# A change to a kernel

A Trainium2 kernel in raw Bass. Each change is traced through the code before it is run; then its result is given, and at the end why.

## The inputs

From the reference program:

~~~python
D_MODEL = 1024
BATCH = 1
SEQ = 128
DEPTH = 2
DEC_BATCH = 1
DEC_SEQ = 128
PAST_LEN = 128
GRID_W = 64
H_M = 4
DH_M = 128
H_R = 4
DH_R = 128
W_M = H_M * DH_M
W_R = H_R * DH_R
N_GATES = 4 * H_M
D_IN = 4 * W_M + N_GATES + 4 * W_R
SPLITS = [W_M, 2 * W_M, 3 * W_M, 4 * W_M, 4 * W_M + N_GATES,
          4 * W_M + N_GATES + W_R, 4 * W_M + N_GATES + 2 * W_R, 4 * W_M + N_GATES + 3 * W_R]
CHUNK = 128
D_FF = 2816
N_EXPERTS = 8
TOP_K = 2
N_DENSE = (DEPTH + 1) // 2
N_MOE = DEPTH // 2
ROPE_BASE = 10000.0
EPS = 1e-6
kernel_name = 'hybrid_mlstm_retention_diffusion_step'
~~~

The reference program's inputs, by name, type and shape:

~~~text
x_prompt: float32 [1, 128, 1024]
x_sample: float32 [1, 128, 1024]
state_mlstm_C: float32 [1, 2, 2, 4, 128, 128]
state_mlstm_n: float32 [1, 2, 2, 4, 128]
state_mlstm_m: float32 [1, 2, 2, 4]
state_ret_S: float32 [1, 2, 2, 4, 128, 128]
c: float32 [1, 1024]
c_ctx: float32 [1024]
norm1_g: float32 [2, 1024]
norm2_g: float32 [2, 1024]
norm_f_g: float32 [1024]
w_ada: float32 [2, 1024, 6144]
b_ada: float32 [2, 6144]
w_in: float32 [2, 1024, 4112]
b_gates: float32 [2, 16]
ret_decay_logit: float32 [2, 2, 4]
mlstm_norm_g: float32 [2, 512]
ret_norm_g: float32 [2, 512]
w_out: float32 [2, 1024, 1024]
ffn_w_gate: float32 [1, 1024, 2816]
ffn_w_up: float32 [1, 1024, 2816]
ffn_w_down: float32 [1, 2816, 1024]
moe_w_router: float32 [1, 1024, 8]
moe_w_gate: float32 [1, 8, 1024, 2816]
moe_w_up: float32 [1, 8, 1024, 2816]
moe_w_down: float32 [1, 8, 2816, 1024]
~~~

## The kernel

This version passes the check below. Parts that the changes do not touch are left out, as marked.

~~~python
from contextlib import ExitStack
import numpy as np
import concourse.bass as bass
from concourse import mybir
ALU = mybir.AluOpType
ACT = mybir.ActivationFunctionType
F32 = mybir.dt.float32
F32R = mybir.dt.float32r
BF16 = mybir.dt.bfloat16
I32 = mybir.dt.int32
U32 = mybir.dt.uint32
AX_X = mybir.AxisListType.X
P = 128
S = 2
D = 1024
KT = D // P
DEPTH = 2
H = 4
WH = H * P
GATES = 4 * H
D_IN = 8 * WH + GATES
QM, KM, VM, OM, GT, QR, KR, VR, GR = (0, WH, 2 * WH, 3 * WH, 4 * WH, 4 * WH + GATES, 5 * WH + GATES,
# ... lines 23 to 25 left out
NE = 8
EPS = 1e-6
GRID_W = 64
SCALE = float(P) ** -0.5
BLK = 512
# ... lines 31 to 42 left out
PT_AFTER, GATHER_AFTER = 48, 55
Y_AT, SCATTER_AFTER = 3, (8, 12)
C_ID, C_TRIF, C_TRIB, C_RELP, C_RELM, C_ONES, C_IOTA = (P * n for n in range(7))
# ... lines 46 to 52 stand in the diff
    t = np.zeros((P, C_ALL), np.float32)
    t[:, C_ID:C_ID + P] = row == col
    t[:, C_TRIF:C_TRIF + P] = row <= col
    t[:, C_TRIB:C_TRIB + P] = row >= col
    t[:, C_RELP:C_RELP + P] = np.maximum(col - row, 0)
    t[:, C_RELM:C_RELM + P] = np.maximum(row - col, 0)
    t[:, C_ONES:C_ONES + P] = 1
# ... lines 60 to 62 left out
    for a, pos in enumerate((np.arange(P) // GRID_W, np.arange(P) % GRID_W)):
        ang = (pos.astype(np.float32)[:, None] * freqs).astype(np.float64)
        t[:, C_COS + a * half:C_COS + (a + 1) * half] = np.cos(ang)
        t[:, C_SIN + a * half:C_SIN + (a + 1) * half] = np.sin(ang)
    t[:, C_POS + 0] = i + 1
# ... lines 68 to 73 stand in the diff
        self.sem = sem
        self.value = {(n, None): k + 1 for k, n in enumerate(first)}
        for l in range(DEPTH):
            base = len(self.value)
            self.value |= {(n, l): base + k + 1 for k, n in enumerate(layer(l))}
        base = len(self.value)
        self.value |= {(n, None): base + k + 1 for k, n in enumerate(last)}
        self.at = 0
    def done(self, ins, name, l=None):
        self.at += 1
        assert self.value[(name, l)] == self.at, (name, l, self.at)
        ins.then_inc(self.sem, 1)
    def wait(self, eng, name, l=None):
        eng.wait_ge(self.sem, self.value[(name, l)])
# ... lines 88 to 105 stand in the diff
    units = []
    def ada(l, *steps):
        tiles = sum(ADA_FILL.get((step, l), 0) for step in steps)
        assert tiles % 4 == 0
        units.extend(left.pop(0) for _ in range(tiles // 4))
    ada(0, "first")
    for l in range(DEPTH):
        ada(l, "xt1")
        units += [("gates", l, 0, 0, [KT * GATES])]
# ... lines 115 to 121 stand in the diff
                ada(l, f"ffn{u}")
            ada(l, "x2")
    assert not left
    return units
def bass_hybrid_backbone(nc, a, o):
    ctx = ExitStack()
    with ctx:
# ... lines 129 to 131 left out
        def sem(name):
            return ctx.enter_context(nc.semaphore(name))
# ... lines 134 to 142 left out
        ET = at("ET", r, [P, 2, H, P])
        ysq = at("ysq", r, [P, 2 * H, P])
        ST = at("ST", r + 4096, [P, 2, H, P])
        upd = at("upd", r + 4096, [P, 2, BLK])
        QT = at("QT", r + 8192, [P, H, P])
# ... lines 148 to 154 left out
        DS = at("DS", r + 24576, [P, H, P])
        TR = at("TR", r + 26624, [P, H, P])
# ... lines 157 to 171 left out
        yh = at("yh", m, [P, D], F32R)
# ... lines 173 to 202 left out
        def small(name, shape, dt=F32):
            n = int(np.prod(shape[1:])) * (2 if dt == BF16 else 4)
            t = at(name, small_at[0], shape, dt)
            small_at[0] += -(-n // 32) * 32
            return t
        cst = small("cst", [P, C_ALL])
        identb = small("identb", [P, P], BF16)
        negm = small("negm", [P, 2, P], BF16)
        modc = [small(f"modc{l}", [P, 48, S]) for l in range(DEPTH)]
        colsA = small("colsA", [P, 96])
        colsB = small("colsB", [P, 80])
        csil = small("csil", [P, 16])
        cond = small("cond", [P, KT, 2 * ADA_W - S])
# ... lines 216 to 219 left out
        rlg = small("rlg", [P, DEPTH, 2 * H])
# ... lines 221 to 234 left out
        em = small("em", [P, 2, S, H])
        wi = small("wi", [P, 2, H])
        dm = small("dm", [P, 2, H])
        MR = small("MR", [2 * H, 2, P])
        nMR = small("nMR", [2 * H, 2, P])
        den = small("den", [P, 2, H])
# ... lines 241 to 248 stand in the diff
        rs = small("rs", [P, S, 8])
        rs2 = small("rs2", [P, S, 8])
        lg = small("lg", [P, S, NE])
# ... lines 252 to 257 left out
        nb = small("nb", [P, NE])
# ... lines 259 to 273 left out
        def bank(n):
            return pb[:, n, :]
        def tiles(n):
            return pb[:, n, :].rearrange("p (t c) -> p t c", c=P)
        raw_ld = [sem(f"raw_ld{n}") for n in range(RAW)]
        moe_ld = [sem(f"moe_ld{n}") for n in range(RAW)]
        hi_done, lo_done, w_used = sem("hi_done"), sem("lo_done"), sem("w_used")
        cond_ld, m0r_ld = sem("cond_ld"), sem("m0r_ld")
        small_ld, state_ld, gfin_ld = sem("small_ld"), sem("state_ld"), sem("gfin_ld")
        ada_sum, ada_rows, ada_turned, ada_cols = (sem(f"ada_{n}") for n in ("sum", "rows", "turned", "cols"))
        in_evA, in_evD = sem("in_evA"), sem("in_evD")
        ffn_silu, ffn_prod = sem("ffn_silu"), sem("ffn_prod")
        ffn_tr, ffn_hTh, ffn_hTl = (sem(n) for n in ("ffn_tr", "ffn_hTh", "ffn_hTl"))
        job_silu, job_prod = sem("job_silu"), sem("job_prod")
        job_tr, job_hTh, job_hTl = (sem(n) for n in ("job_tr", "job_hTh", "job_hTl"))
        sel_ready, ptr_mm, pt_ready = sem("sel_ready"), sem("ptr_mm"), sem("pt_ready")
        sel_step, key_step = sem("sel_step"), sem("key_step")
        gath_mm, xh_ready, xl_ready = sem("gath_mm"), sem("xh_ready"), sem("xl_ready")
        yh_ready, yl_ready, scat_mm, acc_done = sem("yh_ready"), sem("yl_ready"), sem("scat_mm"), sem("acc_done")
        dve_chain, act_chain = sem("dve_chain"), sem("act_chain")
# ... lines 294 to 310 stand in the diff
        units = static_units()
        n_static_halves = sum(len(u[-1]) for u in units)
        halves = []
        for n, u in enumerate(units):
            for k, size in enumerate(u[-1]):
                halves.append((n, k * HALF, size))
        halves_before = [sum(len(u[-1]) for u in units[:n]) for n in range(len(units) + 1)]
        def through(kind, l, b):
            return halves_before[1 + max(n for n, u in enumerate(units) if u[:3] == (kind, l, b))]
        ffn_first = halves_before[min(n for n, u in enumerate(units) if u[0] == "ffn")]
# ... lines 321 to 345 left out
        def _(sp):
# ... lines 347 to 359 left out
            def wait_used(n):
                if units[n][0] == "ada":
                    sp.wait_ge(ada_sum, sum(u[0] == "ada" for u in units[:n + 1]))
                else:
                    sp.wait_ge(lo_done, halves_before[n + 1])
            for n, unit in enumerate(units):
# ... lines 366 to 371 left out
                if kind == "gates":
                    if l > 0:
                        pe_st.wait(sp, "o1", l - 1)
# ... lines 375 to 399 left out
            pe_st.wait(sp, "gb2", 1)
# ... lines 401 to 410 left out
        def _(pool):
            dve_st.wait(pool, "prep")
# ... lines 413 to 416 left out
            for l in range(DEPTH):
# ... lines 418 to 420 left out
                act_st.wait(pool, "stc", l)
# ... lines 422 to 424 left out
                dve_st.wait(pool, "nr", l)
                pool.dma_start(o["new_n"][0, l].rearrange("d h p -> (d h) p"), nrow[:, :]).then_inc(n_out, 16)
                act_st.wait(pool, "rstc", l)
# ... lines 428 to 431 left out
        def _(act):
            chain = [0]
            pos = [0]
            def link(ins):
                chain[0] += 1
                ins.then_inc(act_chain, 1)
                act.wait_ge(act_chain, chain[0])
            def copy(out, in_, scale=1.0):
                return nc.scalar.activation(out, in_, ACT.Copy, scale=scale)
            def split(n=1):
                for _ in range(n):
                    q = pos[0]
                    u, off, size = halves[q]
                    if off == 0:
                        act.wait_ge(raw_ld[u % RAW], 16 * (u // RAW + 1))
                    if q >= HLS:
                        act.wait_ge(w_used, q - HLS + 1)
                    copy(hi[q % HLS][:, 0:size], raw[u % RAW][:, off:off + size]).then_inc(hi_done, 1)
                    pos[0] += 1
            def rsqrt(src, n, name, l=None):
                link(nc.scalar.activation(ln_v[:, :, 0:n], src, ACT.Ln))
                act_st.done(nc.scalar.activation(rs[:, :, 0:n], ln_v[:, :, 0:n], ACT.Exp, scale=-0.5), name, l)
            def norm_sums(name, step, l=None, l_step=None):
                for s in range(S):
                    if step:
                        dve_st.wait(act, step + "a" * (1 - s), l_step)
# ... lines 458 to 464 stand in the diff
            def norm(k, l):
                dve_st.wait(act, f"v{k}", l)
                rsqrt(ss[:, :, 0:1], 1, f"rs{k}", l)
                dve_st.wait(act, f"rf{k}", l)
                act_st.done(copy(N1[:, 1, :], x[:, 1, :], rs[:, 1, 0:1]), f"xn{k}", l)
                ada_rows_out(3 * l + (0 if k == 1 else 2))
# ... lines 471 to 473 left out
                for t in range(KT):
                    ins = nc.scalar.activation(N2[:, 1, t, :], tiles(2 + t // 4)[:, t % 4, :], ACT.Identity,
                                               scale=scol[:, t, 1:2], bias=modc[l][:, shift + t, 1:2])
# ... lines 477 to 486 left out
            def gate_rows(name, l, dst=n1_tiles):
                for s, step in enumerate((name + "a", name)):
                    pe_st.wait(act, step, l)
# ... lines 490 to 492 left out
            def ffn_act(split_half, pace, ns, i, first, silu, hTh, sems):
                silu_sem, prod, tr, hTh_sem = sems
                lag, t_after = pace
                def do_silu(j):
                    w = BLK if j < 5 else F - 5 * BLK
                    act.wait_ge(w_used, i * HALVES_FFN + (first + GATE_END[j] + 1))
# ... lines 499 to 503 left out
                def do_hT(j):
                    nt = 4 if j < 5 else 2
                    for s in range(ns):
                        act.wait_ge(tr, i * (6 * ns) + (ns * j + s + 1))
                        copy(hTh[:, 4 * j:4 * j + nt, s, :], tiles(4 + s)[:, 0:nt, :]).then_inc(hTh_sem, 1)
# ... lines 509 to 529 left out
            dve_st.wait(act, "rnab")
            link(nc.scalar.activation(rtmp[:, :, :], rtmp[:, :, :], ACT.Exp))
            act_st.done(nc.scalar.activation(rtmp[:, :, :], rtmp[:, :, :], ACT.Ln, bias=1.0), "rlp")
            dve_st.wait(act, "rarg")
            act_st.done(nc.scalar.activation(dqk[:, :, :, :], dqk[:, :, :, :], ACT.Exp), "rdec")
            for l in range(DEPTH):
# ... lines 536 to 539 left out
                split(3)
                dve_st.wait(act, "gates", l)
                link(nc.scalar.activation(nab[:, :, :], nab[:, :, :], ACT.Exp))
                act_st.done(nc.scalar.activation(lp[:, :, :], nab[:, :, :], ACT.Ln, bias=1.0), "gate_e", l)
                def block_out(b):
                    act.wait_ge(w_used, through("in", l, b))
                    c = b * BLK + (GATES if b >= 4 else 0)
                    copy(p[:, 0, c:c + BLK], bank(b % 2 * 2)).then_inc(in_evA, 1)
                for b in range(8):
                    if b:
# ... lines 550 to 569 stand in the diff
                    pe_st.wait(act, f"mb{s}", l)
                    if s:
                        dve_st.wait(act, "vw", l)
                    for d in range(2):
                        for h in range(H):
# ... lines 575 to 580 stand in the diff
                            act.wait_ge(st_out, 16 * 4 * l)
                        for d in range(2):
                            ins = copy(STC[:, d, :, :], tiles(d))
                        act_st.done(ins, "stc", l)
                    pe_st.wait(act, f"qkr{s}", l)
                    act_st.done(copy(KTt[:, :, :], tiles(3)), f"ktr{s}", l)
                    if s == 0:
                        pe_st.wait(act, "rst", l)
                        act.wait_ge(st_out, 16 * (4 * l + 2))
# ... lines 590 to 606 stand in the diff
                    gate_rows("gb2", l)
                    ffn_act(lambda h: split(1), PACE_DENSE, S, 0, ffn_first, silu_d, hTh_d,
                            (ffn_silu, ffn_prod, ffn_tr, ffn_hTh))
            pe_st.wait(act, "nat", 1)
            for s in range(S):
# ... lines 612 to 617 stand in the diff
                act.wait_ge(gath_mm, n + 1)
                for k in range(2):
                    copy(XTh[0][:, 4 * k:4 * k + 4, :], tiles(6 + k)).then_inc(xh_ready, 1)
            def y_hi(n):
                act.wait_ge(w_used, n * HALVES_FFN + n_static_halves)
                act.wait_ge(pt_ready, n)
                for c in range(2):
                    copy(yh[:, c * BLK:(c + 1) * BLK], bank(2 + c), gs[:, 0:1]).then_inc(yh_ready, 1)
# ... lines 626 to 649 left out
        def _(dve):
# ... lines 651 to 653 left out
            def link(ins):
                chain[0] += 1
                ins.then_inc(dve_chain, 1)
                dve.wait_ge(dve_chain, chain[0])
            def split(n=1):
                for _ in range(n):
                    q = pos[0]
                    u, off, size = halves[q]
                    dve.wait_ge(hi_done, q + 1)
                    v.tensor_tensor(lo[q % HLS][:, 0:size], raw[u % RAW][:, off:off + size],
                                    hi[q % HLS][:, 0:size].bitcast(F32), ALU.subtract).then_inc(lo_done, 1)
                    pos[0] += 1
# ... lines 666 to 676 left out
            def negative_abs(out, z):
                return v.scalar_tensor_tensor(out=out, in0=z, scalar=-1.0, in1=z, op0=ALU.mult, op1=ALU.min)
            def log_sigmoid(out, z, softplus):
                return v.scalar_tensor_tensor(out=out, in0=z, scalar=0.0, in1=softplus, op0=ALU.min,
                                              op1=ALU.subtract)
            def mean(n, width, name, l=None):
                dve_st.done(v.tensor_scalar(ss[:, :, 0:n], ss[:, :, 0:n], 1.0 / width, EPS, ALU.mult, ALU.add),
# ... lines 684 to 695 stand in the diff
                mean(1, D, f"v{k}", l)
                act_st.wait(dve, f"rs{k}", l)
                refine(1, f"rf{k}", l)
                dve_st.done(v.tensor_scalar(N1[:, 0, :], x[:, 0, :], rs[:, 0, 0:1], None, ALU.mult), f"xn{k}", l)
                batch = 3 * l + (0 if k == 1 else 2)
                modulation(batch)
                dve.wait_ge(ada_cols, batch + 1)
# ... lines 703 to 715 left out
                if (k, l) != (2, 1):
                    for s, step in enumerate((f"xh{k}a", f"xh{k}")):
                        act_st.wait(dve, step, l)
# ... lines 719 to 729 left out
            def ffn_dve(split_half, pace, ns, i, first, silu, act_t, hTh, hTl, sems):
                silu_sem, prod, tr, hTh_sem, hTl_sem = sems
                lag, t_after = pace
                def do_prod(j):
                    w = BLK if j < 5 else F - 5 * BLK
                    for s in range(ns):
                        dve.wait_ge(silu_sem, i * (6 * ns) + (ns * j + s + 1))
                        dve.wait_ge(w_used, i * HALVES_FFN + (first + UP_END[j] + 1))
# ... lines 738 to 758 left out
            v.tensor_scalar(negm[:, 0, :], trif, 1.0, BIG, ALU.subtract, ALU.mult)
            v.tensor_scalar(negm[:, 1, :], trib, 1.0, BIG, ALU.subtract, ALU.mult)
            dve_st.done(v.memset(m0r[:, :, :], 0.0), "prep")
            pe_st.wait(dve, "cols")
# ... lines 763 to 771 stand in the diff
            link(log_sigmoid(rlg[:, :, :], retl[:, :, :], rtmp[:, :, :]))
            for d in range(4):
                ins = v.tensor_scalar(dqk[:, :, d, :], rlg[:, :, d % 2 * H:(d % 2 + 1) * H],
                                      cst[:, C_POS + d:C_POS + d + 1], None, ALU.mult)
            dve_st.done(ins, "rarg")
            for l in range(DEPTH):
                norm(1, l)
                split(3)
# ... lines 780 to 785 left out
                def block_out(b):
                    dve.wait_ge(w_used, through("in", l, b))
                    c = b * BLK + (GATES if b >= 4 else 0)
                    v.tensor_copy(p[:, 1, c:c + BLK], bank(b % 2 * 2 + 1)).then_inc(in_evD, 1)
                for b in range(8):
# ... lines 791 to 794 left out
                    if b == 0:
                        act_st.wait(dve, "gate_e", l)
# ... lines 797 to 800 left out
                    if b == 2:
                        pe_st.wait(dve, "bcum", l)
                        link(v.tensor_copy(Bc[:, :, :, :],
                                           bank(5)[:, 0:16].rearrange("p (d s h) -> p d s h", d=2, s=S)))
                        for d in range(2):
# ... lines 806 to 811 stand in the diff
                        link(v.tensor_copy(AR[:, :, :],
                                           bank(5)[0:2 * H, 0:2 * P].rearrange("p (d c) -> p d c", d=2)))
                        v.tensor_tensor_scan(MR[:, 0, :], AR[:, 0, :], AR[:, 0, :], m0r[:, l, 0:1],
# ... lines 815 to 817 left out
                        dve_st.done(v.tensor_scalar(nMR[:, :, :], MR[:, :, :], -1.0, None, ALU.mult), "mr", l)
# ... lines 819 to 828 left out
                dve.wait_ge(in_evD, 8 * l + 8)
                dve.wait_ge(in_evA, 8 * l + 8)
                qk = p[:, 1, QR:QR + 2 * WH].rearrange("p (h a f c) -> p h a f c", a=2, f=2, c=32)
                x1, x2 = qk[:, :, :, 0, :], qk[:, :, :, 1, :]
                def table(c0):
                    t = cst[:, c0:c0 + 64].rearrange("p (o a c) -> p o a c", o=1, a=2)
                    return t.to_broadcast([P, 2 * H, 2, 32])
                v.tensor_tensor(rope1[:, :, :, :], x2, table(C_SIN), ALU.mult)
                link(v.tensor_tensor(rope2[:, :, :, :], x1, table(C_SIN), ALU.mult))
                v.tensor_tensor(x1, x1, table(C_COS), ALU.mult)
                link(v.tensor_tensor(x2, x2, table(C_COS), ALU.mult))
# ... lines 840 to 851 stand in the diff
                    act_st.wait(dve, f"et{s}", l)
                    pe_st.wait(dve, f"pqk{s}", l)
                    for d in range(2):
                        ins = v.scalar_tensor_tensor(out=ST[:, d, :, :], in0=tiles(4), scalar=SCALE,
                                                     in1=ET[:, d, :, :], op0=ALU.mult, op1=ALU.mult)
# ... lines 857 to 863 stand in the diff
                        dve_st.done(ins, "vw", l)
                    pe_st.wait(dve, f"num{s}", l)
                    act_st.wait(dve, "wi", l)
                    def small8(c0):
                        return bank(4)[:, c0:c0 + 8].rearrange("p (d h) -> p d h", d=2)
                    if s == 0:
                        link(v.tensor_copy(dent[:, :, :], small8(0)))
                    else:
                        link(v.tensor_tensor(dent[:, :, :], small8(8), wi[:, :, :], ALU.mult))
# ... lines 873 to 881 left out
                    def sum_terms(terms, h0, first):
                        for n, (bk, scalar) in enumerate(terms):
                            for h in range(H):
                                y = yy[:, s, h0 + h, :]
                                if n == 0 and first:
                                    ins = v.tensor_scalar(y, tiles(bk)[:, h, :], scalar(h), None, ALU.mult)
                                else:
                                    ins = v.scalar_tensor_tensor(out=y, in0=tiles(bk)[:, h, :], scalar=scalar(h),
                                                                 in1=y, op0=ALU.mult, op1=ALU.add)
                            if n + 1 < len(terms):
                                link(ins)
                        return ins
# ... lines 894 to 901 stand in the diff
                    pe_st.wait(dve, f"qkr{s}", l)
                    dve_st.done(v.tensor_copy(QT[:, :, :], tiles(2)), f"qtr{s}", l)
                    pe_st.wait(dve, f"pr{s}", l)
                    dve_st.done(v.scalar_tensor_tensor(out=ST[:, 0, :, :], in0=tiles(4), scalar=SCALE,
                                                       in1=DS[:, :, :], op0=ALU.mult, op1=ALU.mult),
                                f"str{s}", l)
                    if s == 0:
                        pe_st.wait(dve, "cst", l)
# ... lines 910 to 924 left out
                for s in range(S):
                    link(v.tensor_tensor(ysq[:, :, :], yy[:, s, :, :], yy[:, s, :, :], ALU.mult))
                    link(v.tensor_reduce(ss[:, s, :], ysq[:, :, :], AX_X, ALU.add))
                mean(8, P, "hv", l)
                act_st.wait(dve, "hrs", l)
                act_st.wait(dve, "sig", l)
                refine(8)
                for s in range(S):
                    for h in range(2 * H):
                        c = OM + h * P if h < H else GR + (h - H) * P
                        ins = v.scalar_tensor_tensor(out=yy[:, s, h, :], in0=yy[:, s, h, :],
# ... lines 936 to 944 stand in the diff
                                                     scalar=colsB[:, g:g + 1],
# ... lines 946 to 952 stand in the diff
                norm(2, l)
                if l == 0:
                    ffn_dve(lambda h: split(1), PACE_DENSE, S, 0, ffn_first, silu_d, act_d, hTh_d, hTl_d,
                            (ffn_silu, ffn_prod, ffn_tr, ffn_hTh, ffn_hTl))
                    act_st.wait(dve, "gb2", l)
                    residual([(s, c, 2 * s + c) for s in range(S) for c in range(2)],
                             lambda s, c: ffn_first + HALVES_FFN, "x2", l)
            pe_st.wait(dve, "xt2", 1)
# ... lines 961 to 995 left out
            for s in range(S):
                ins = v.tensor_tensor(slots[:, s, :], bank(5)[:, 8 * s:8 * s + 8], nb[:, :], ALU.add)
            link(ins)
            for k, t in enumerate((M1, M2)):
                link(v.tensor_tensor(stmp[:, :, :], t[:, :, :], slots[:, :, :], ALU.mult))
                link(v.tensor_reduce(keys[:, k, :], stmp[:, :, :], AX_X, ALU.add))
            starts = st_i[0:1, :].rearrange("p (o e) -> p o e", o=1).to_broadcast([1, MAX_JOBS, NE])
            number = cst[0:1, C_IOTA:C_IOTA + MAX_JOBS].rearrange("p (j o) -> p j o", o=1)
            link(v.tensor_tensor(jt[:, :, :], starts, number.to_broadcast([1, MAX_JOBS, NE]), ALU.is_le))
# ... lines 1005 to 1010 stand in the diff
                    ins = v.tensor_scalar(P2[:, s, :], iota, keys[:, 1, s:s + 1], None, ALU.is_equal)
                ins.then_inc(sel_step, 1)
            def select_sum():
                v.tensor_tensor(Pr[:, :, :], P1[:, :, :], P2[:, :, :], ALU.add).then_inc(sel_ready, 1)
# ... lines 1015 to 1029 left out
            def accumulate(n, s):
                for c in range(2):
                    dve.wait_ge(scat_mm, n * 4 + (2 * s + c + 1))
                    v.tensor_tensor(N1[:, s, c * BLK:(c + 1) * BLK], bank(6 + c),
                                    N1[:, s, c * BLK:(c + 1) * BLK], ALU.add).then_inc(acc_done, 1)
# ... lines 1035 to 1067 left out
            act_st.wait(dve, "gb2", 1)
# ... lines 1069 to 1082 left out
        def _(pe):
            mm = nc.tensor.matmul
# ... lines 1085 to 1094 left out
            def turn(out, in_, n=P):
                return nc.tensor.transpose(out, in_, cst[0:n, C_ID:C_ID + n])
# ... lines 1097 to 1111 left out
            def ffn_pe(take_half, pace, ns, i, xt, act_t, hTh, hTl, down_banks, sems, extra):
# ... lines 1113 to 1123 left out
                for h in range(HALVES_FFN):
                    if h < 44:
# ... lines 1126 to 1132 left out
                        for s in range(ns):
                            out = bank(2 * s + is_up)[:, 0:w]
                            for k in range(kts):
                                kt = part * kts + k
# ... lines 1137 to 1158 left out
            turn(bank(4)[:, 0:96], rowsA[:, :], 96)
            pe_st.done(turn(bank(5)[:, 0:80], rowsB[:, :], 80), "cols")
            dve_st.wait(pe, "cond")
            ada_at = [0]
            ada_unit = [n for n, u in enumerate(units) if u[0] == "ada"]
# ... lines 1164 to 1170 stand in the diff
                    if kt % 4 == 0:
                        pe.wait_ge(raw_ld[u % RAW], 16 * (u // RAW + 1))
# ... lines 1173 to 1179 stand in the diff
            def ada_turns(batch):
                pe.wait_ge(ada_rows, batch + 1)
                for t in range(4):
                    ins = turn(bank(7)[:, t * ADA_W:(t + 1) * ADA_W], adarow[:, t * P:(t + 1) * P], ADA_W)
                ins.then_inc(ada_turned, 1)
            fill("first", 0)
            for l in range(DEPTH):
# ... lines 1187 to 1192 left out
                for s, step in enumerate(("xl1a", "xl1")):
                    dve_st.wait(pe, step, l)
# ... lines 1195 to 1198 left out
                for b in range(8):
                    n = 8 * l + b
                    if n >= 2:
                        pe.wait_ge(in_evA, n - 1)
                        pe.wait_ge(in_evD, n - 1)
                    for k in range(4):
                        q = take()
                        for s in range(S):
                            for t in range(2):
                                kt = 2 * k + t
# ... lines 1209 to 1227 left out
                pe.wait_ge(in_evA, 8 * l + 8)
                pe.wait_ge(in_evD, 8 * l + 8)
                pe.wait_ge(state_ld, 32 * (l + 1))
                def head(s, c0, h):
                    return p[:, s, c0 + h * P:c0 + (h + 1) * P]
# ... lines 1233 to 1243 left out
                for s in range(S):
                    if s:
                        dve_st.wait(pe, "qtr0", l)
                    turn_qk(s, QM, KM, f"qk{s}")
                    dve_st.wait(pe, "mc", l)
                    if s:
                        act_st.wait(pe, "rstc", l)
                    for d in range(2):
                        mm(bank(d), identb[:, :],
                           negm[:, d:d + 1, :].to_broadcast([P, H, P]), start=True, stop=True)
                        for h in range(H):
                            r = s * H + h
                            ins = mm(tiles(d)[:, h, :], cst[0:2 * H, C_ID + r:C_ID + r + 1].to_broadcast([2 * H, P]),
                                     nMR[:, d, :], start=False, stop=True, skip_group_check=True)
                    pe_st.done(ins, f"mb{s}", l)
                    fill(f"mb{s}", l)
                    act_st.wait(pe, f"kt{s}", l)
                    dve_st.wait(pe, f"qt{s}", l)
                    scores(f"pqk{s}")
# ... lines 1263 to 1280 stand in the diff
                        dve_st.wait(pe, "vw", l)
                        act_st.wait(pe, "et0", l)
                        for d in range(2):
                            for h in range(H):
                                ins = mm(tiles(d)[:, h, :], head(0, KM, h), VW[:, d, h, :], start=True, stop=True)
# ... lines 1286 to 1298 stand in the diff
                    turn_qk(s, QR, KR, f"qkr{s}")
                    act_st.wait(pe, f"ktr{s}", l)
                    dve_st.wait(pe, f"qtr{s}", l)
                    scores(f"pr{s}")
                    dve_st.wait(pe, f"str{s}", l)
                    for h in range(H):
                        ins = mm(tiles(5)[:, h, :], ST[:, 0, h, :], head(s, VR, h), start=True, stop=True)
# ... lines 1306 to 1311 left out
                    if s == 0:
                        act_st.wait(pe, "stc", l)
                        dve_st.wait(pe, "vwr", l)
# ... lines 1315 to 1331 left out
                for b in range(2):
                    for k in range(4):
                        q = take()
                        for s in range(S):
                            for t in range(2):
                                kt = 2 * k + t
# ... lines 1338 to 1344 left out
                if l == 0:
# ... lines 1346 to 1349 left out
                    act_st.wait(pe, "gb2", l)
# ... lines 1351 to 1357 left out
                    fill("x2", l)
            dve_st.wait(pe, "h2a", 1)
            act_st.wait(pe, "h2", 1)
            for s in range(S):
                for kt in range(KT):
                    ins = mm(bank(4)[:, NE * s:NE * s + NE], N2[:, s, kt, :], wr[:, kt, :],
                             start=(kt == 0), stop=(kt == KT - 1))
            pe_st.done(ins, "router", 1)
            for s in range(S):
# ... lines 1367 to 1378 stand in the diff
                    out = tiles(6 + t // 4)[:, t % 4, :]
                    for s in range(S):
                        mm(out, nath[:, s, t * P:(t + 1) * P], Pr[:, s, :], start=(s == 0), stop=False)
                        ins = mm(out, natl[:, s, t * P:(t + 1) * P], Pr[:, s, :], start=False, stop=(s == S - 1))
                ins.then_inc(gath_mm, 1)
            def scatter(n, s):
                pe.wait_ge(yl_ready, n * 2 + 2)
                for c in range(2):
# ... lines 1387 to 1390 left out
                    mm(bank(6 + c), PT[:, s, :], yl[:, cols], start=False, stop=True).then_inc(scat_mm, 1)
# ... lines 1392 to 1440 left out
~~~

## The check

Each version is built for the chip and then run in the instruction-level simulator with its race detector on. The run must end, and the outputs must be finite and agree with the reference within bounds. A version can fail by a data race, a semaphore race, a deadlock, NaN or inf, wrong values, a read of memory that it has not written, or a refusal by the build. The simulator fills memory that was never written with NaN and refuses most reads of bytes that still belong to an earlier tile.

## Change 1, to the kernel above

~~~diff
--- before.py
+++ after.py
@@ -46,7 +46,8 @@
 C_COS = 7 * P
 C_SIN = C_COS + 64
 C_POS = C_SIN + 64
-C_ALL = C_POS + 4
+C_UNIT = C_POS + 4
+C_ALL = C_UNIT + 4 * H - 1
 def shape_constants():
     i = np.arange(P, dtype=np.float64)
     row, col = i[:, None], i[None, :]
@@ -68,6 +69,7 @@
     t[:, C_POS + 1] = P - i
     t[:, C_POS + 2] = P - 1 - i
     t[:, C_POS + 3] = i
+    t[:, C_UNIT + 2 * H - 1] = 1
     return t
 class Stages:
     def __init__(self, sem, first, layer, last):
@@ -88,18 +90,19 @@
 RAW_MOE_SLOT = [k for n in (8, 7, 6, 6, 6) for k in range(n)]
 def last_user(slots, n):
     return next(m for m in range(n - 1, n - 1 - len(slots), -1) if slots[m % len(slots)] == slots[n])
-ADA_NB = 4
-ADA_W = S * ADA_NB
+ADA_BATCHES = [4, 4, 4, 4, 2, 4, 2]
+ADA_AT = [sum(ADA_BATCHES[:n]) for n in range(len(ADA_BATCHES) + 1)]
+ADA_W = S * max(ADA_BATCHES)
 ADA_FILL = {("first", 0): 32,
             ("mb0", 0): 2, ("pqk0", 0): 5, ("num0", 0): 3, ("cst", 0): 3, ("qkr0", 0): 2, ("pr0", 0): 2,
             ("o0", 0): 1, ("rst", 0): 2, ("mb1", 0): 2, ("pqk1", 0): 5, ("qkr1", 0): 1, ("pr1", 0): 1, ("o1", 0): 3,
             ("gb1", 0): 10, ("yt", 0): 10, ("x1", 0): 12,
             ("xt2", 0): 4, ("gb2", 0): 4, ("ffn12", 0): 8, ("x2", 0): 16,
             ("xt1", 1): 8,
-            ("mb0", 1): 2, ("pqk0", 1): 4, ("num0", 1): 3, ("cst", 1): 2, ("qkr0", 1): 1, ("pr0", 1): 1,
-            ("rst", 1): 2, ("mb1", 1): 1, ("pqk1", 1): 4, ("qkr1", 1): 1, ("o1", 1): 3,
-            ("gb1", 1): 10, ("yt", 1): 10, ("x1", 1): 12}
-ADA_BEFORE_OUT = ["mb0", "pqk0", "num0", "cst", "qkr0", "pr0", "o0", "rst", "mb1", "pqk1", "num1", "qkr1", "pr1",
+            ("mb0", 1): 2, ("pqk0", 1): 3, ("num0", 1): 1, ("rst", 1): 1, ("mb1", 1): 1, ("pqk1", 1): 3,
+            ("o1", 1): 1, ("gb1", 1): 8, ("yt", 1): 8, ("x1", 1): 12,
+            ("xt2", 1): 6, ("nat", 1): 10}
+ADA_BEFORE_OUT = ["mb0", "pqk0", "den0", "num0", "cst", "qkr0", "pr0", "o0", "rst", "mb1", "pqk1", "den1", "num1", "qkr1", "pr1",
                   "o1", "gb1", "yt"]
 def static_units():
     left = [("ada", l, b, h, []) for l in range(DEPTH) for b in range(6 * D // BLK) for h in range(2)]
@@ -115,7 +118,7 @@
         units += [("in", l, b, h, [HALF, HALF]) for b in range(8) for h in range(2)]
         ada(l, *ADA_BEFORE_OUT)
         units += [("out", l, b, h, [HALF, HALF]) for b in range(D // BLK) for h in range(2)]
-        ada(l, "x1", "xt2", "gb2")
+        ada(l, "x1", "xt2", "gb2", "nat")
         if l == 0:
             for u in range(UNITS_FFN):
                 units += [("ffn", l, u, 0, [HALF, HALF])]
@@ -241,8 +244,9 @@
         dent = small("dent", [P, 2, H])
         rden = small("rden", [P, 2, S, H])
         wrd = small("wrd", [P, 2, H])
-        wn = small("wn", [P, 2, H])
-        ncol = small("ncol", [P, 2 * H])
+        wn = small("wn", [P, H, 2 * H + 1])
+        n0 = small("n0", [P, DEPTH, H, 2 * H + 1])
+        denr = small("denr", [2 * H, 2, P])
         nrow = small("nrow", [2 * H, P])
         ss = small("ss", [P, S, 8])
         ln_v = small("ln_v", [P, S, 8])
@@ -294,17 +298,17 @@
         st_out, m_out, n_out, y_out = sem("st_out"), sem("m_out"), sem("n_out"), sem("y_out")
         pe_st = Stages(sem("pe_stage"), ["cols"], lambda l: [
             "xt1a", "xt1", "bcum", "arow", "mcol",
-            "qk0", "mb0", "pqk0", "num0", "cst", "nst", "nrow", "qkr0", "pr0", "o0", "rst",
-            "qk1", "mb1", "pqk1", "num1", "qkr1", "pr1", "o1", "gb1a", "gb1", "yt", "xt2a", "xt2",
+            "qk0", "mb0", "pqk0", "den0", "num0", "cst", "nst", "qkr0", "pr0", "o0", "rst",
+            "qk1", "mb1", "pqk1", "den1", "num1", "qkr1", "pr1", "o1", "gb1a", "gb1", "yt", "xt2a", "xt2",
             *(["gb2a", "gb2"] if l == 0 else ["router", "nat", "rank", "gb2a", "gb2"])], [])
         act_st = Stages(sem("act_stage"), ["csil", "rlp", "rdec"], lambda l: [
-            "sq1", "rs1", "xn1", "h1", "xh1a", "xh1", "gate_e", "dse", "em", "wi", "sig",
-            "kt0", "et0", "stc", "ktr0", "rstc",
-            "kt1", "et1", "ktr1", "gb1a", "gb1", "hrs", "yh", "sq2", "rs2", "xn2", "h2",
+            "sq1", "rs1", "xn1", "h1", "xh1a", "xh1", "gate_e", "dse", "em", "wi",
+            "kt0", "et0", "den0", "stc", "ktr0", "rstc",
+            "kt1", "et1", "den1", "ktr1", "sig", "gb1a", "gb1", "hrs", "yha", "yh", "sq2", "rs2", "xn2", "h2",
             *(["xh2a", "xh2", "gb2a", "gb2"] if l == 0 else ["nath", "we", "gb2a", "gb2"])], ["sqf", "rsf"])
-        dve_st = Stages(sem("dve_stage"), ["prep", "cond", "rnab", "rarg"], lambda l: [
+        dve_st = Stages(sem("dve_stage"), ["prep", "cond", "n0", "rnab", "rarg"], lambda l: [
             "v1", "rf1", "xn1", "mod1", "h1a", "xl1a", "xl1", "gates", "fl", "ba", "mr", "mc", "rope",
-            "qt0", "st0", "vw", "y0", "nc", "nr", "qtr0", "str0", "vwr", "yr0",
+            "qt0", "st0", "vw", "y0", "nr", "qtr0", "str0", "vwr", "yr0",
             "qt1", "st1", "y1", "qtr1", "str1", "yr1", "hv", "yn", "yl", "x1a", "x1",
             "v2", "rf2", "xn2", "mod2", "h2a",
             *(["xl2a", "xl2", "x2a", "x2"] if l == 0 else ["natl", "top", "masks", "route", "x2a", "x2"])], ["vf", "yf"])
@@ -458,7 +462,7 @@
                     ins = nc.scalar.activation(N1[:, s, :], x[:, s, :], ACT.Square, accum_out=ss[:, s, 0:1])
                 act_st.done(ins, name, l)
             def ada_rows_out(batch):
-                act.wait_ge(ada_sum, 2 * ADA_NB * (batch + 1))
+                act.wait_ge(ada_sum, 2 * ADA_AT[batch + 1])
                 if batch:
                     act.wait_ge(ada_turned, batch)
                 copy(adarow[:, :], bank(7)[0:ADA_W, :]).then_inc(ada_rows, 1)
@@ -550,20 +554,17 @@
                         split(2)
                         block_out(b - 1)
                     split(2)
+                    if b == 1:
+                        for h in range(H):
+                            nc.scalar.activation(DS[:, h, :], cst[:, C_RELP:C_RELP + P], ACT.Exp,
+                                                 scale=rlg[:, l, h:h + 1])
+                            ins = nc.scalar.activation(TR[:, h, :], cst[:, C_RELM:C_RELM + P], ACT.Exp,
+                                                       scale=rlg[:, l, H + h:H + h + 1])
+                        act_st.done(ins, "dse", l)
                 block_out(7)
-                for h in range(H):
-                    nc.scalar.activation(DS[:, h, :], cst[:, C_RELP:C_RELP + P], ACT.Exp,
-                                         scale=rlg[:, l, h:h + 1])
-                    ins = nc.scalar.activation(TR[:, h, :], cst[:, C_RELM:C_RELM + P], ACT.Exp,
-                                               scale=rlg[:, l, H + h:H + h + 1])
-                act_st.done(ins, "dse", l)
                 dve_st.wait(act, "mc", l)
                 act_st.done(nc.scalar.activation(em[:, :, :, :], mrow[:, :, :, :], ACT.Exp, scale=-1.0), "em", l)
                 act_st.done(nc.scalar.activation(wi[:, :, :], dm[:, :, :], ACT.Exp), "wi", l)
-                act.wait_ge(in_evD, 8 * l + 8)
-                act.wait_ge(in_evA, 8 * l + 8)
-                nc.scalar.activation(p[:, :, OM:OM + WH], p[:, :, OM:OM + WH], ACT.Sigmoid)
-                act_st.done(nc.scalar.activation(p[:, :, GR:GR + WH], p[:, :, GR:GR + WH], ACT.Silu), "sig", l)
                 for s in range(S):
                     pe_st.wait(act, f"qk{s}", l)
                     act_st.done(copy(KTt[:, :, :], tiles(3)), f"kt{s}", l)
@@ -575,6 +576,8 @@
                             ins = nc.scalar.activation(ET[:, d, h, :], tiles(d)[:, h, :], ACT.Exp,
                                                        bias=Ac[:, d, s, h:h + 1])
                     act_st.done(ins, f"et{s}", l)
+                    pe_st.wait(act, f"den{s}", l)
+                    act_st.done(copy(denr[:, 0:s + 1, :], tiles(4)[0:2 * H, 0:s + 1, :]), f"den{s}", l)
                     if s == 0:
                         pe_st.wait(act, "cst", l)
                         if l:
@@ -590,17 +593,22 @@
                         for d in range(2):
                             ins = copy(STC[:, d, :, :], tiles(d))
                         act_st.done(ins, "rstc", l)
+                act.wait_ge(in_evD, 8 * l + 8)
+                act.wait_ge(in_evA, 8 * l + 8)
+                nc.scalar.activation(p[:, :, OM:OM + WH], p[:, :, OM:OM + WH], ACT.Sigmoid)
+                act_st.done(nc.scalar.activation(p[:, :, GR:GR + WH], p[:, :, GR:GR + WH], ACT.Silu), "sig", l)
                 ada_rows_out(3 * l + 1)
                 gate_rows("gb1", l)
                 dve_st.wait(act, "hv", l)
                 rsqrt(ss[:, :, :], 8, "hrs", l)
+                split(3)
                 pe_st.wait(act, "yt", l)
-                for s in range(S):
+                for s, step in enumerate(("yha", "yh")):
                     for t in range(KT):
                         g = 48 + 4 * l + t if t < H else 56 + 4 * l + t - H
                         ins = copy(XTh[s][:, t, :], tiles(2 * s + t // 4)[:, t % 4, :], colsB[:, g:g + 1])
-                act_st.done(ins, "yh", l)
-                split(8)
+                    act_st.done(ins, step, l)
+                split(5)
                 norm_sums("sq2", "x1", l, l)
                 norm(2, l)
                 if l == 0:
@@ -612,6 +620,7 @@
                 for k in range(2):
                     ins = copy(nath[:, s, k * BLK:(k + 1) * BLK], bank(2 * s + k))
             act_st.done(ins, "nath", 1)
+            ada_rows_out(6)
             dve_st.wait(act, "top", 1)
             act_st.done(nc.scalar.activation(wts[:, 1, :], wts[:, 0, :], ACT.Exp), "we", 1)
             def gather_hi(n):
@@ -684,12 +693,13 @@
                             name, l)
             def modulation(batch):
                 dve.wait_ge(ada_turned, batch + 1)
-                l, b = batch // 3, batch % 3 * ADA_NB
-                bias = colsA[:, 48 * l + 4 * b:48 * l + 4 * (b + ADA_NB)]
+                nb = ADA_BATCHES[batch]
+                l, b = divmod(ADA_AT[batch], 6 * D // BLK)
+                bias = colsA[:, 48 * l + 4 * b:48 * l + 4 * (b + nb)]
                 v.tensor_tensor(
-                    modc[l][:, 4 * b:4 * (b + ADA_NB), :].rearrange("p (b t) s -> p b t s", t=4),
-                    bank(7)[:, 0:4 * ADA_W].rearrange("p (t b s) -> p b t s", t=4, s=S),
-                    bias.rearrange("p (b t o) -> p b t o", t=4, o=1).to_broadcast([P, ADA_NB, 4, S]), ALU.add)\
+                    modc[l][:, 4 * b:4 * (b + nb), :].rearrange("p (b t) s -> p b t s", t=4),
+                    bank(7)[:, 0:4 * ADA_W].rearrange("p (t b s) -> p b t s", t=4, s=S)[:, 0:nb, :, :],
+                    bias.rearrange("p (b t o) -> p b t o", t=4, o=1).to_broadcast([P, nb, 4, S]), ALU.add)\
                     .then_inc(ada_cols, 1)
             def norm(k, l):
                 act_st.wait(dve, f"sq{k}", l)
@@ -763,9 +773,15 @@
             v.tensor_copy(colsA[:, :], bank(4)[:, 0:96])
             act_st.wait(dve, "csil")
             v.tensor_copy(colsB[:, :], bank(5)[:, 0:80])
+            v.memset(wn[:, :, :], 0.0)
+            v.memset(n0[:, :, :, :], 0.0)
             link(v.memset(cond[:, :, :], 0.0))
             dve_st.done(v.tensor_copy(cond[:, :, ADA_W - S:ADA_W], csil[:, :].rearrange("p (s k) -> p k s", s=S)),
                         "cond")
+            for l in range(DEPTH):
+                for d in range(2):
+                    ins = v.tensor_copy(n0[:, l, :, H * d], colsB[:, 64 + 8 * l + 4 * d:68 + 8 * l + 4 * d])
+            dve_st.done(ins, "n0")
             dve.wait_ge(small_ld, 16 * 6)
             dve_st.done(negative_abs(rtmp[:, :, :], retl[:, :, :]), "rnab")
             act_st.wait(dve, "rlp")
@@ -806,6 +822,13 @@
                             ins = v.tensor_tensor(Ac[:, d, :, :], gt[:, :, d * H:(d + 1) * H], Bc[:, d, :, :],
                                                   ALU.subtract)
                         dve_st.done(ins, "ba", l)
+                    if b == 3:
+                        act_st.wait(dve, "dse", l)
+                        for t, c0 in ((DS, C_TRIF), (TR, C_TRIB)):
+                            mask = cst[:, c0:c0 + P].rearrange("p (o c) -> p o c", o=1).to_broadcast([P, H, P])
+                            ins = v.tensor_tensor(t[:, :, :], t[:, :, :], mask, ALU.mult)
+                        link(ins)
+                        link(v.tensor_tensor(DS[:, :, :], DS[:, :, :], TR[:, :, :], ALU.add))
                     if b == 4:
                         pe_st.wait(dve, "arow", l)
                         dve.wait_ge(m0r_ld, 16 * 4)
@@ -840,12 +863,6 @@
                 v.tensor_tensor(x1, x1, rope1[:, :, :, :], ALU.subtract)
                 dve_st.done(v.tensor_tensor(x2, x2, rope2[:, :, :, :], ALU.add), "rope", l)
                 dve_st.wait(dve, "rope", l)
-                act_st.wait(dve, "dse", l)
-                for t, c0 in ((DS, C_TRIF), (TR, C_TRIB)):
-                    mask = cst[:, c0:c0 + P].rearrange("p (o c) -> p o c", o=1).to_broadcast([P, H, P])
-                    ins = v.tensor_tensor(t[:, :, :], t[:, :, :], mask, ALU.mult)
-                link(ins)
-                link(v.tensor_tensor(DS[:, :, :], DS[:, :, :], TR[:, :, :], ALU.add))
                 for s in range(S):
                     pe_st.wait(dve, f"qk{s}", l)
                     dve_st.done(v.tensor_copy(QT[:, :, :], tiles(2)), f"qt{s}", l)
@@ -857,7 +874,7 @@
                     dve_st.done(ins, f"st{s}", l)
                     if s == 0:
                         for d, end in ((0, P - 1), (1, 0)):
-                            v.tensor_scalar(wn[:, d, :], ET[:, d, :, end], SCALE, None, ALU.mult)
+                            v.tensor_scalar(wn[:, :, H * d], ET[:, d, :, end], SCALE, None, ALU.mult)
                             for h in range(H):
                                 ins = v.tensor_scalar(VW[:, d, h, :], p[:, 0, VM + h * P:VM + (h + 1) * P],
                                                       ET[:, d, h, end:end + 1], SCALE, ALU.mult, ALU.mult)
@@ -894,8 +911,6 @@
                     dve_st.done(sum_terms(terms, 0, True), f"y{s}", l)
                     if s == 0:
                         pe_st.wait(dve, "nst", l)
-                        dve_st.done(v.tensor_copy(ncol[:, :], bank(4)[:, 0:8]), "nc", l)
-                        pe_st.wait(dve, "nrow", l)
                         if l:
                             dve.wait_ge(n_out, 16 * l)
                         dve_st.done(v.tensor_copy(nrow[:, :], bank(4)[0:2 * H, 0:P]), "nr", l)
@@ -936,9 +951,10 @@
                                                      scalar=rs[:, s, h:h + 1], in1=p[:, s, c:c + P],
                                                      op0=ALU.mult, op1=ALU.mult)
                 dve_st.done(ins, "yn", l)
+                split(3)
                 pe_st.wait(dve, "yt", l)
-                act_st.wait(dve, "yh", l)
-                for s in range(S):
+                for s, step in enumerate(("yha", "yh")):
+                    act_st.wait(dve, step, l)
                     for t in range(KT):
                         g = 48 + 4 * l + t if t < H else 56 + 4 * l + t - H
                         ins = v.scalar_tensor_tensor(out=XTl[s][:, t, :], in0=tiles(2 * s + t // 4)[:, t % 4, :],
@@ -946,7 +962,7 @@
                                                      in1=XTh[s][:, t, :].bitcast(F32), op0=ALU.mult,
                                                      op1=ALU.subtract)
                 dve_st.done(ins, "yl", l)
-                split(8)
+                split(5)
                 act_st.wait(dve, "gb1", l)
                 residual([(s, c, 2 * c + s) for c in range(2) for s in range(S)],
                          lambda s, c: through("out", l, c), "x1", l)
@@ -1005,6 +1021,7 @@
             link(v.tensor_reduce(jtf[:, 0:MAX_JOBS], jt[:, :, :], AX_X, ALU.add))
             link(v.tensor_scalar(jtf[:, 0:MAX_JOBS], jtf[:, 0:MAX_JOBS], 1.0, None, ALU.subtract))
             dve_st.done(v.tensor_copy(jti[:, :], jtf[:, :]), "route", 1)
+            modulation(6)
             def select():
                 for s in range(S):
                     v.tensor_scalar(P1[:, s, :], iota, keys[:, 0, s:s + 1], None, ALU.is_equal)
@@ -1164,7 +1181,8 @@
             def fill(step, l):
                 for _ in range(ADA_FILL.get((step, l), 0)):
                     k, kt = divmod(ada_at[0], KT)
-                    batch, j = divmod(k, ADA_NB)
+                    batch = max(m for m, first in enumerate(ADA_AT) if first <= k)
+                    j = k - ADA_AT[batch]
                     u = ada_unit[2 * k + kt // 4]
                     if batch and j == kt == 0:
                         pe.wait_ge(ada_cols, batch)
@@ -1173,7 +1191,7 @@
                     c0 = ADA_W - S - S * j
                     ins = mm(bank(7)[0:ADA_W, :], cond[:, kt, c0:c0 + ADA_W],
                              raw[u % RAW][:, kt % 4 * BLK:(kt % 4 + 1) * BLK],
-                             start=(j == kt == 0), stop=(j == ADA_NB - 1 and kt == KT - 1))
+                             start=(j == kt == 0), stop=(j == ADA_BATCHES[batch] - 1 and kt == KT - 1))
                     if kt % 4 == 3:
                         ins.then_inc(ada_sum, 1)
                     ada_at[0] += 1
@@ -1263,18 +1281,23 @@
                     dve_st.wait(pe, f"st{s}", l)
                     for d in range(2):
                         for h in range(H):
-                            mm(tiles(5 + d)[:, h, :], ST[:, d, h, :], head(s, VM, h), start=True, stop=True)
+                            c0 = C_UNIT + 2 * H - 1 - (H * d + h)
+                            ins = mm(tiles(4)[0:2 * H, 0, :], cst[:, c0:c0 + 2 * H], ST[:, d, h, :],
+                                     start=(d == h == 0), stop=(d == 1 and h == H - 1))
+                    if s == 1:
+                        n0_l = n0[:, l, :, :].rearrange("p h c -> p (h c)")
+                        for h in range(H):
+                            ins = mm(tiles(4)[0:2 * H, 1, :], n0_l[:, 8 * h:8 * h + 2 * H], QT[:, h, :],
+                                     start=(h == 0), stop=(h == H - 1))
+                    pe_st.done(ins, f"den{s}", l)
                     for d in range(2):
                         for h in range(H):
-                            ins = mm(bank(4)[:, 4 * d + h:4 * d + h + 1], ST[:, d, h, :], cst[:, C_ONES:C_ONES + 1],
-                                     start=True, stop=True)
-                    if s == 1:
-                        for d in range(2):
-                            for h in range(H):
-                                g = 64 + 8 * l + 4 * d + h
+                            mm(tiles(5 + d)[:, h, :], ST[:, d, h, :], head(s, VM, h), start=True, stop=True)
+                            if s == 1:
                                 mm(tiles(2 + d)[:, h, :], QT[:, h, :], CM[:, d, h, :], start=True, stop=True)
-                                ins = mm(bank(4)[:, 8 + 4 * d + h:9 + 4 * d + h], QT[:, h, :], colsB[:, g:g + 1],
-                                         start=True, stop=True)
+                    act_st.wait(pe, f"den{s}", l)
+                    for k in range(s + 1):
+                        ins = turn(bank(4)[:, 2 * H * k:2 * H * (k + 1)], denr[:, k, :], 2 * H)
                     pe_st.done(ins, f"num{s}", l)
                     fill(f"num{s}", l)
                     if s == 0:
@@ -1286,13 +1309,11 @@
                         pe_st.done(ins, "cst", l)
                         fill("cst", l)
                         dve_st.wait(pe, "y0", l)
-                        for d in range(2):
-                            for h in range(H):
-                                ins = mm(bank(4)[:, 4 * d + h:4 * d + h + 1], head(0, KM, h), wn[:, d, h:h + 1],
-                                         start=True, stop=True)
+                        wn_h = wn[:, :, :].rearrange("p h c -> p (h c)")
+                        for h in range(H):
+                            ins = mm(bank(4)[0:2 * H, 0:P], wn_h[:, 8 * h:8 * h + 2 * H], head(0, KM, h),
+                                     start=(h == 0), stop=(h == H - 1))
                         pe_st.done(ins, "nst", l)
-                        dve_st.wait(pe, "nc", l)
-                        pe_st.done(turn(bank(4)[0:2 * H, 0:P], ncol[:, :]), "nrow", l)
                     else:
                         dve_st.wait(pe, "y1", l)
                         dve_st.wait(pe, "rope", l)
@@ -1367,12 +1388,14 @@
                 for t in range(KT):
                     ins = turn(tiles(2 * s + t // 4)[:, t % 4, :], N2[:, s, t, :])
             pe_st.done(ins, "nat", 1)
+            fill("nat", 1)
             dve_st.wait(pe, "masks", 1)
             mm(bank(5)[:, 0:8], trif, MK[:, 0, :], start=True, stop=True)
             mm(bank(5)[:, 8:16], trif, MK[:, 1, :], start=True, stop=False)
             mm(bank(5)[:, 8:16], ones, MK[:, 0, :], start=False, stop=True)
             mm(bank(5)[:, 16:24], ones, MK[:, 0, :], start=True, stop=False)
             pe_st.done(mm(bank(5)[:, 16:24], ones, MK[:, 1, :], start=False, stop=True), "rank", 1)
+            ada_turns(6)
             def gather(n):
                 pe.wait_ge(sel_ready, n + 1)
                 for t in range(KT):
~~~

### Trace

1. The hunks, in order.
   - Constants: `C_ALL` grows by 15 columns; `t[:, C_UNIT + 7] = 1` is a single column of ones.
   - Ada tables: `ADA_BATCHES = [4, 4, 4, 4, 2, 4, 2]`, `ADA_AT`, new layer 1 fill counts, new steps `den0`, `den1`, `nat`. They touch bank 7, `raw`, `ada_sum`, `ada_rows`, `ada_turned`, `ada_cols`.
   - Buffers: `wn` becomes 9-wide per head, `n0` (9-wide per head) and `denr` are new, `ncol` goes.
   - Stage lists: `den{s}` added, `nc`/`nrow` removed, `sig` moved, `yha` and `n0` added.
   - Scalar: `ada_rows_out` threshold, `dse` at b == 1, `sig` after the s loop, `denr` copy from bank 4, `split(8)` becomes 3 + 5, `ada_rows_out(6)`.
   - Vector: `modulation` sizes, memsets and `n0` copies, the DS/TR mask at b == 3, `wn` layout, one copy fewer, split 3 + 5, `modulation(6)`.
   - PE: batch lookup in `fill`, denominators as `[8, 128]` rows in bank 4 and then turns, `nst` as rows, `fill("nat", 1)`, `ada_turns(6)`.

2. Unit column. For (d, h), `c0 = C_UNIT + 7 - (4d + h)` and the width is 8. At (0,0) the slice is C_UNIT+7 to +14, ending at `C_ALL`; at (1,3) it is C_UNIT+0 to +7. The one falls in output row 4d + h each time, so the eight matmuls accumulate one row each. In bounds.

3. `n0` and `wn`. The flat window is 8h to 8h+7 and the entry (h, 4d) is at 9h + 4d. The windows hold: h=0: 0, 4; h=1: 9, 13; h=2: 18, 22; h=3: 27, 31. These are window rows 4d + h with no stray entry. The gaps are zero from `v.memset(wn[:, :, :], 0.0)` and `v.memset(n0...)`, which run before `link(v.memset(cond...))`. Vector is a strict FIFO, and the `n0` copies follow that link. PE reads `n0` long after later Vector stages. Closed.

4. Bank 4 in the denominator. Is Vector still reading `tiles(4)` when PE writes row sums? `dve_st.wait(pe, f"st{s}", l)` precedes the matmuls. The first has `start=True`. At s == 1 the second group starts only after the first has issued its stop; the Trainium skill (PSUM page) says that a first matmul clears bits and not data, so the finished columns 0–127 survive. Scalar copies after `den{s}`, and PE turns into bank 4 only after `act_st.wait(pe, f"den{s}", l)`. The turn takes `[8, 128]` to `[128, 8]` at columns 0 and 8, which `small8(0)` and `small8(8)` read. Closed.

5. Stage order. PE emits `pqk`, `den`, `num`, `cst`, `nst`, matching its list. Scalar emits `gate_e`, `dse`, `em`, `wi`, and later `kt`, `et`, `den`, then `stc` or `ktr`; `sig` comes after `ktr1`. Vector drops `nc`. These orders agree with the lists. Vector's wait for `dse` at b == 3 is after Scalar's b == 1 emission. Whether DS and TR alias a buffer live at b == 1 rests on left-out address lines and is not decided here.

6. Ada blocks. The batches sum to 24, and 2 layers × 12 blocks = 24. `ADA_AT = [0, 4, 8, 12, 16, 18, 22, 24]`. `divmod` by 12 gives batch 3 → (1, 0), batch 4 → (1, 4), batch 5 → (1, 6), batch 6 → (1, 10). The bias and `modc` slices both cover 4·nb columns. For nb = 2 the rows of j = 0 and 1 are right, the remaining rows being zero. `modulation` reads only `[:, 0:nb]`. Closed.

7. Unit counts. Layer 0 before `out`: 32 + 20 = 52. Layer 1 before `out`: 2+3+1+1+1+3+1 = 12, plus 8 + 8 = 28. Layer 1 after: 12 + 6 + 10 = 28. All are multiples of 4, so the assertion holds. The total is 128 + 8 + 28 + 28 = 192 = 24 × 8. Closed.

8. Does every `fill` stay within a batch whose predecessor has been drained? The cumulative matmul count is 32 after `first`. Layer 0 mixing adds 2+5+3+3+2+2+1+2+2+5+1+1+3 = 32, giving 64. `gb1`, `yt`, `x1` give 96. `xt2`, `gb2`, `ffn12`, `x2` add 4+4+8+16, giving 128. These are the ends of batches 0, 1, 2 and 3.

9. Layer 1. `xt1` makes 136, `mb0` 138, `pqk0` 141, `num0` 142, `rst` 143, `mb1` 144. Batch 4 has only blocks 16 and 17, matmuls 128 to 143, so it is complete at 144. The next one belongs to `pqk1`: `divmod(144, 8)` = (18, 0), batch 5, j = 0. There `pe.wait_ge(ada_cols, batch)` waits for `ada_cols >= 5`.

10. Who gives the fifth `ada_cols`? The increment is in `modulation`, so it is `modulation(4)`, behind `dve.wait_ge(ada_turned, 5)`. That is `ada_turns(4)` on PE, behind `pe.wait_ge(ada_rows, 5)`. The fifth `ada_rows` is Scalar's `ada_rows_out(3 * l + 1)` at l = 1. It stands after the whole s loop, behind `pe_st.wait(act, "qkr1", 1)` for `ktr1`. PE signals `qkr1` in `turn_qk(s, QR, KR, ...)`, after the `pqk1` and `num1` steps. A PE queue held at the fill never reaches it.

11. Could the fill calls sit elsewhere, since the call for `pqk{s}` and the call of `ada_turns(3 * l + 1)` are left out? The layer 0 counts settle it. `ada_rows_out(1)` waits for `ada_sum >= 16`, which is 64 matmuls, and those include the three of `("o1", 0)`. So `ada_turns(1)` must come after `fill("o1", 0)` in the working kernel, otherwise layer 0 itself would stop. The layer 1 body runs the same loop, so `ada_turns(4)` comes after `fill("o1", 1)`. By then the counts reach 148, four past batch 4's end. Even the single matmul of `("o1", 1)` lies beyond 144, so wherever the `pqk1` call stands among the mixing steps, the batch 5 wait precedes `ada_turns(4)`.

12. Did the earlier table avoid this? Its layer 1 mixing was 24, and 8 + 24 = 32 was exactly the old batch 4. The new batch 4 leaves room for 8 mixing matmuls, and the table places 12. The later steps, 4 + 8 + 8 + 12 = 32, fill batch 5 exactly, which is why the totals still agree while the boundary is crossed early. The suspicion stands.

13. Remaining places. `xt2` and `nat` supply 6 + 10 = 16 for batch 6, whose wait for `ada_cols >= 6` follows `norm(2, 1)`'s `modulation(5)`; that part fits. `XTh` in two stages: Vector waits `yha` and then `yh` before each s, while its bank reads and Scalar's are on different s after the first. Both wait for PE's `yt`. Scalar may work on banks 2 and 3 while Vector reads banks 0 and 1, so there is no shared bank. `split(3)` sits before `yt` on both engines; the slot depth `HLS` is left out.

14. Weighing. One cycle is certain on every schedule: PE in the layer 1 fill waits for `ada_cols` 5, Vector for `ada_turned` 5, PE's own later turn for `ada_rows` 5, and Scalar for PE's `qkr1`. No fault was established in layer 0. An earlier risk is unseen aliasing of DS and TR. The forecast is a hang in the second half of layer 1's mixing.

Verdict before the run: it deadlocks (chance of passing: 4 in 100).

### Result

The version deadlocked.

~~~text
DeadlockException: Deadlock detected!
simulate(): machine quiescent with 7 timeline(s) still parked — deadlock:
  Core 0: PE waits for DVE, DVE waits for PE.
  The program has branches, so an instruction said to be still to come may never run.
  Core 0: PE is stuck at I-6166 (EventSemaphore, just before kernel.py:1192): ada_cols (Sem127) is 4 and must be >= 5. DVE I-2853 (TensorTensor, kernel.py:699) would add 1, but comes 34 instructions after I-2804, where DVE is stuck; 2 more instructions would add to it.
  Core 0: DVE is stuck at I-2804 (EventSemaphore, just before kernel.py:889): pe_stage (Sem158) is 51 and must be >= 53. PE I-6182 (Matmult, kernel.py:1290) would add 1, but comes 15 instructions after I-6166, where PE is stuck; 14 more instructions would add to it.
  Core 0: PL is stuck at I-7364 (EventSemaphore, just after kernel.py:433): barrier_Pool_Activation_PE_DVE_SP_gather (Sem96) is 0 and must be >= 4. SP I-7361 (Drain) would add 1, but comes 145 instructions after I-414, where SP is stuck; 3 more instructions would add to it.
  Core 0: ACT is stuck at I-1452 (Activation, kernel.py:444): pe_stage (Sem158) is 51 and must be >= 52. PE I-6182 (Matmult, kernel.py:1290) would add 1, but comes 15 instructions after I-6166, where PE is stuck; 14 more instructions would add to it.
  Core 0: SP is stuck at I-414 (DMACopy, kernel.py:374): ada_sum (Sem124) is 36 and must be >= 37. PE I-6231 (Matmult, kernel.py:1192) would add 1, but comes 60 instructions after I-6166, where PE is stuck; 11 more instructions would add to it.
~~~

## Trying a fix

Steps 9 to 12 found it. PE's stop at `ada_cols` 4 of 5, with `ada_sum` at 36, is matmul 144 in `pqk1`'s fill. ACT needs `pe_stage` 52, `den1`; DVE needs 53, `num1`. Layer 1 mixing must supply 8 matmuls, and `gb1`, `yt`, `x1` 32.

~~~diff
--- before.py
+++ after.py
@@ -100,6 +100,6 @@
             ("xt2", 0): 4, ("gb2", 0): 4, ("ffn12", 0): 8, ("x2", 0): 16,
             ("xt1", 1): 8,
-            ("mb0", 1): 2, ("pqk0", 1): 3, ("num0", 1): 1, ("rst", 1): 1, ("mb1", 1): 1, ("pqk1", 1): 3,
-            ("o1", 1): 1, ("gb1", 1): 8, ("yt", 1): 8, ("x1", 1): 12,
+            ("mb0", 1): 2, ("pqk0", 1): 2, ("num0", 1): 1, ("rst", 1): 1, ("pqk1", 1): 1,
+            ("o1", 1): 1, ("gb1", 1): 10, ("yt", 1): 10, ("x1", 1): 12,
             ("xt2", 1): 6, ("nat", 1): 10}
 ADA_BEFORE_OUT = ["mb0", "pqk0", "den0", "num0", "cst", "qkr0", "pr0", "o0", "rst", "mb1", "pqk1", "den1", "num1", "qkr1", "pr1",
~~~

Mixing now gives 8, ending batch 4 at 144 with `o1`. The next 32 reach 176, and `xt2` with `nat` reach 192. Units before and after `out` remain 28 matmuls each, and the tail `gb1` 10, `yt` 10 matches layer 0, which ran. The remaining risk is the untested end: batch 6, bank 7 before the gather, and left-out readers of the last gate columns that may still count only six batches. Chance of passing: 82 in 100.

The patched version passed the check.

The run confirms that no wait is left unmet and that batch 6 and its later readers pass; the patched version was not run on a chip. The patch cures the fault and adds no wait. Four filler matmuls move out of the mixing into `gb1` and `yt`: one from `pqk0`, one from `mb1`, two from `pqk1`. The forecast's doubt about readers that count six batches was a guess at left-out lines. No run tested the other hunks of change 1 alone.

## Why change 1 failed

The deciding rule comes from the code: a batch's first matmul must not be queued before the turns and the addition of the previous batch can be reached, and batch 4 is taken out only after the mixing. The earlier table was protected by a batch of four blocks, 8 + 24 = 32.

A chip would hang too: the Trainium skill's page on debugging hangs lists unsatisfiable semaphore waits as a cause.

The trace in hindsight. Steps 9 and 10 decided it. Step 14 misplaces two engines: "Vector for `ada_turned` 5" is false, since Vector stops before it, at the wait for `num1`, and "Scalar for PE's `qkr1`" is false, since Scalar stops at the wait for `den1`. Step 11 worked around left-out lines by deriving from layer 0's counts where `ada_turns` must stand; the message fits this. Step 5's doubt about DS and TR sharing memory and step 13's about `HLS` rested on left-out lines; the patched version keeps those edits and passes, which settles both for the check.

To carry over. When batch sizes of interleaved filler work change, add up the fills in issue order and check that none crosses a batch boundary before the point where the previous batch is drained; totals that still agree do not show this.
